# A change to a kernel

A Trainium2 kernel in raw Bass. Each change is traced through the code before it is run; then its result is given, and at the end why.

## The inputs

From the reference program:

~~~python
D_MODEL = 1024
BATCH = 1
SEQ = 256
DEPTH = 2
GLA_HEADS = 4
GLA_VW = D_MODEL // 2
GLA_DV = GLA_VW // GLA_HEADS
GLA_KW = GLA_VW // 2
GLA_DK = GLA_KW // GLA_HEADS
GLA_LORA = 16
GLA_TAU = 16.0
GLA_CHUNK = 64
RWKV_W = D_MODEL - GLA_VW
RWKV_HEAD = 64
RWKV_HEADS = RWKV_W // RWKV_HEAD
RWKV_W_LORA = 32
RWKV_A_LORA = 32
RWKV_G_LORA = 96
RWKV_LNX_EPS = 64e-5
ATT_HEADS = 8
ATT_HEAD = D_MODEL // ATT_HEADS
IDX_HEADS = 8
IDX_DIM = 64
TOPK_MAX = 256
Q_BLOCK = 128
ROPE_THETA = 10000.0
NEG = -1e30
PEER_HEADS = 8
PEER_DKEY = 128
PEER_NKEYS = 128
PEER_N_EXPERTS = PEER_NKEYS * PEER_NKEYS
PEER_TOPK = 16
PEER_TOKEN_BLOCK = 128
DN_ALPHA = (2 * DEPTH) ** 0.25
DN_BETA = (8 * DEPTH) ** -0.25
LN_EPS = 1e-5
N_EVEN = (DEPTH + 1) // 2
N_ODD = DEPTH // 2
GLA_SPLITS = (GLA_KW, GLA_KW, GLA_VW, GLA_VW, GLA_LORA)
RWKV_SPLITS = (RWKV_W, RWKV_W, RWKV_W, RWKV_W_LORA, RWKV_A_LORA, RWKV_G_LORA)
GLA_IN = sum(GLA_SPLITS)
RWKV_IN = sum(RWKV_SPLITS)
F32 = jnp.float32
def setup_inputs(seed=0):
    out = dict(first_inputs(seed))
    for name, value in second_inputs(seed + 1).items():
        if name != "x":
            out[name + "_2"] = value
    return out
def setup_inputs(seed=0):
    import zlib
    import numpy as np
    out = dict(_drawn_inputs(seed))
    spreads = {}
    factors = {'gla_a_b': 3.246,
     'rwkv_w2': 8.0,
     'rwkv_lnx_b': 2.705,
     'norm_mix_g_2': 3.392,
     'conv_b_2': 11.827,
     'conv_ln_g_2': 18.013,
     'conv_ln_b_2': 16.28,
     'hgrn_onorm_g_2': 8.0,
     'norm_xa_g_2': 8.0,
     'norm_mem_g_2': 7.655,
     'router_group_b_2': 64.0,
     'router_expert_b_2': 43.904,
     'final_norm_g_2': 7.858,
     'norm_ffn_g_2': 8.0,
     'router_group_w_2': 3.857,
     'router_expert_w_2': 3.713,
     'moe_w_gate_2': 3.492,
     'moe_w_up_2': 3.306,
     'moe_w_down_2': 3.3}
    for name, (base, spread) in spreads.items():
        noise = np.random.default_rng([zlib.crc32(name.encode()), seed]).standard_normal(out[name].shape)
        drawn = base * np.exp(spread * noise) if base else spread * noise
        out[name] = jnp.asarray(drawn.astype(out[name].dtype))
    for name, factor in factors.items():
        out[name] = (out[name] * factor).astype(out[name].dtype)
    return out
~~~

## The kernel

This version passes the check below. Parts that the changes do not touch are left out, as marked.

~~~python
from contextlib import ExitStack
import numpy as np
import concourse.bass as bass
from concourse import mybir
ALU = mybir.AluOpType
ACT = mybir.ActivationFunctionType
AXX = mybir.AxisListType.X
F32 = mybir.dt.float32
U32 = mybir.dt.uint32
I32 = mybir.dt.int32
F32R = mybir.dt.float32r
P = 128
T = 256
TT = T // P
D = 1024
KD = D // P
# ... lines 17 to 23 left out
RMS_EPS = 1e-6
NEG = -1e30
TAKEN = -3e38
NKEYS = 128
# ... lines 28 to 32 left out
JC = 2
TG = 32
JG = 8
PEER_SLOTS = NKEYS // JC
# ... lines 37 to 56 left out
for _name, _n in [("gla_w2", 256), ("w2", 512), ("a2", 512), ("g2", 512), ("router", KD * 36)]:
# ... lines 58 to 62 left out
for _name, _n in [("ident", 128), ("iota", 128),
# ... lines 64 to 66 left out
                  ("causal", 512), ("ones", 128)]:
    CONST[_name] = (_at, _n)
# ... lines 69 to 75 stand in the diff
SEQ = {}
_n = 0
for _i, _name in enumerate(FIX):
    SEQ[_name] = _n
    _n += 1
SEQ["moe"] = _n
# ... lines 82 to 111 left out
def two_blocks(nc, x, mem, consts, cols, rows, small, subk, wfix, peer, moe, gtab, ctab, kvtab, out):
# ... lines 113 to 128 left out
    arena = nc.alloc_sbuf_tensor("arena", [P, 23800], F32)
# ... lines 130 to 133 left out
    def A(off, *shape):
        n = 1
        for d in shape:
            n *= d
        v = arena[:, off:off + n]
        if len(shape) == 2:
            return v.rearrange("p (a b) -> p a b", a=shape[0])
        if len(shape) == 3:
            return v.rearrange("p (a b c) -> p a b c", a=shape[0], b=shape[1])
        return v
# ... lines 144 to 156 left out
    def bank(b, *shape):
        v = ps[:, b, :]
        n = 1
        for d in shape:
            n *= d
        v = v[:, 0:n] if shape else v
        if len(shape) == 2:
            return v.rearrange("p (a b) -> p a b", a=shape[0])
        if len(shape) == 3:
            return v.rearrange("p (a b c) -> p a b c", a=shape[0], b=shape[1])
        return v
# ... lines 168 to 176 left out
    def S(name):
        if name not in sems:
            sems[name] = nc.alloc_semaphore(name)
        return sems[name]
    full = [S(f"slot{s}_loaded") for s in range(NSLOT)]
    used = {"gqk": ("ein_mm", 2), "gsm": ("ein_mm", 4), "gv": ("ein_mm", 6), "gg": ("ein_mm", 8),
            "rr": ("ein_mm", 10), "rk": ("ein_mm", 12), "rv": ("ein_mm", 14),
            "eo0": ("eo_mm", 1), "eo1": ("eo_mm", 2),
            "oqi": ("odd_tensor", 1), "okv": ("odd_tensor", 2), "oq0": ("odd_tensor", 3), "oq1": ("odd_tensor", 4),
            "oo0": ("odd_tensor", 14), "oo1": ("odd_tensor", 15),
            "co": ("yc_mm", 1), "ho": ("yr_mm", 2), "mo0": ("mo_mm", 1), "mo1": ("mo_mm", 2),
            "xq0": ("xa_mm", 2), "xq1": ("xa_mm", 4), "xk0": ("memory_mm", 6), "xk1": ("memory_mm", 8),
            "xv0": ("memory_mm", 10), "xv1": ("memory_mm", 12), "xo0": ("xo_mm", 1), "xo1": ("xo_mm", 2)}
    for n, name in enumerate(["w2a", "w2g", "w2q", "w2f", "w2i", "w2gr", "w2gc0", "w2gc1", "w2gq0", "w2gq1"]):
        used[name] = ("in2_mm", 2 * n + 2)
# ... lines 192 to 198 stand in the diff
        ["xt0", "ct0", "xtp0", "xto", "oqt", "xtp1", "xt1", "mt", "xxt", "xft"])}
    EVEN_ACT = {step: n + 1 for n, step in enumerate(
        ["act_gz", "act_gz2", "gla_l", "gla_exp", "rw_small", "rw_sig", "rw_sig2", "rw_g", "rw_nrm", "rw_exp"])}
    EVEN_DVE = {step: n + 1 for n, step in enumerate(
        ["gla_z", "gla_b", "gla_qk", "rw_mix", "gla_state", "rw_free", "rw_sq", "rw_L", "rw_sq2", "rw_rk", "rw_tilde"])}
    ODD_PE = {"oin_mm": 1, "oi_mm": 5, "os_mm": 6, "ol_mm": 8, "opt_mm": 10, "oo_mm": 11, "oout_mm": 14}
# ... lines 205 to 211 stand in the diff
        ins.then_inc(S("dve_step"), 1)
        nc.vector.wait_ge(S("dve_step"), dve_steps[0])
    def pe_transpose_tokens(pe, src, use):
        for tt in range(TT):
# ... lines 216 to 220 left out
    def take_transposed(dve, dst, use, gain=None):
        for tt in range(TT):
            for q in range(2):
                g = 2 * tt + q
                dve.wait_ge(S("rows_turned"), ROWS_T[use] + g + 1)
                if gain is None:
                    dve.tensor_copy(dst[:, 4 * q:4 * q + 4, tt * P:(tt + 1) * P], bank(g, 4, P)).then_inc(S("rows_taken"), 1)
# ... lines 228 to 232 left out
    def pe_channels(pe, w, c0, n, rhs, b, o, kd=KD):
        for k in range(kd):
            last = pe.matmul(ps[0:n, b, o:o + T], w[:, k, c0:c0 + n], rhs[:, k, :], start=(k == 0), stop=(k == kd - 1))
        return last
    def pe_tokens(pe, w, c0, n, lhs, tt, b, kd=KD):
        for k in range(kd):
            last = pe.matmul(ps[:, b, 0:n], lhs[:, k, tt * P:(tt + 1) * P], w[:, k, c0:c0 + n],
                             start=(k == 0), stop=(k == kd - 1))
        return last
    def slot(name, cols_, kd=KD):
        return ring[:, SEQ[name] % NSLOT, 0:kd * cols_].rearrange("p (k n) -> p k n", k=kd)
    def layer_norm_rows(dve, key, n_parts, src, width, eps, tmp):
# ... lines 245 to 248 left out
        dve.tensor_scalar(tmp[:, :, 14:15], tmp[:, :, 13:14], eps, None, ALU.add).then_inc(S("variance"), 1)
        dve.wait_ge(S("deviation"), NORM[key])
# ... lines 251 to 253 left out
    def std_on_scalar(act, key, v):
        act.wait_ge(S("variance"), NORM[key])
        act.activation(v, v, ACT.Sqrt).then_inc(S("deviation"), 1)
    def dve_rms(dve, key, src, width, rs, tmp, dst):
        link(dve.tensor_tensor(tmp, src, src, ALU.mult))
        link(dve.tensor_reduce(rs, tmp, AXX, ALU.add))
        dve.tensor_scalar(rs, rs, 1.0 / width, RMS_EPS, ALU.mult, ALU.add).then_inc(S("variance"), 1)
        dve.wait_ge(S("deviation"), NORM[key])
        link(dve.reciprocal(rs, rs))
        return dve.tensor_tensor(dst, src, along(rs, width), ALU.mult)
# ... lines 264 to 312 left out
    def load_ln_rows(pool, name, free, count):
        pool.wait_ge(free, count)
        o = ROWS[name + "_g"][0]
        pool.dma_start(lnrow[:, :, :].rearrange("p a d -> p (a d)"),
                       rows[0:1, o:o + 2 * D].to_broadcast([P, 2 * D])).then_inc(S("lnrow_in"), 16)
# ... lines 318 to 321 left out
    def even_tensor(pe):
# ... lines 323 to 334 left out
        def pair_of_tiles(name):
            chunk_wait(pe, SEQ[name])
# ... lines 337 to 341 left out
        def two_token_tiles(name):
            chunk_wait(pe, SEQ[name])
            for tt in range(TT):
                pe_tokens(pe, slot(name, 512), 0, 512, xT, tt, turn()).then_inc(mm, 1)
        pair_of_tiles("gqk")
        chunk_wait(pe, SEQ["gsm"])
# ... lines 348 to 350 left out
        pe_channels(pe, w, 16, 32, xT, b, T).then_inc(mm, 1)
        b = turn()
        pe_channels(pe, w, 48, 32, xT, b, 0)
        pe_channels(pe, w, 80, 96, xT, b, T).then_inc(mm, 1)
# ... lines 355 to 364 left out
        for tt in range(TT):
# ... lines 366 to 387 left out
        for tt in range(TT):
# ... lines 389 to 411 left out
        for tt in range(TT):
# ... lines 413 to 416 left out
        for tt in range(TT):
# ... lines 418 to 430 left out
        for tt in range(TT):
# ... lines 432 to 533 left out
        for tt in range(TT):
# ... lines 535 to 547 left out
        for h in range(2):
            name = f"eo{h}"
            chunk_wait(pe, SEQ[name])
# ... lines 551 to 553 left out
    def even_scalar(act):
        mm, ev = S("ein_mm"), S("ein_ev")
        act.wait_ge(mm, 1)
        act.copy(gqT, bank(0, 2, T)).then_inc(ev, 1)
        act.wait_ge(mm, 2)
        act.copy(gkT, bank(1, 2, T)).then_inc(ev, 1)
# ... lines 560 to 562 left out
        act.copy(rsm[0:32, 0, 1:T + 1], ps[0:32, 2, T:2 * T]).then_inc(ev, 1)
        act.wait_ge(mm, 4)
        act.copy(rsm[0:32, 1, 1:T + 1], ps[0:32, 3, 0:T])
        act.copy(rsm[0:96, 2, 1:T + 1], ps[0:96, 3, T:2 * T]).then_inc(ev, 1)
# ... lines 567 to 572 left out
        for g in range(4, 6):
            act.wait_ge(mm, g + 1)
            act.copy(gv[:, g - 4, :], bank(g % 4)).then_inc(ev, 1)
# ... lines 576 to 583 left out
        for g in range(8, 14):
            act.wait_ge(mm, g + 1)
            n, h = (g - 8) // 2, g % 2
            act.copy(raw[n][:, 2 * h:2 * h + 2, 1:T + 1], bank(g % 4, 2, T)).then_inc(ev, 1)
# ... lines 588 to 600 left out
        for tt in range(TT):
# ... lines 602 to 611 left out
        act.wait_ge(S("variance"), NORM["gla"])
        act.activation(ms, ms, ACT.Sqrt).then_inc(S("deviation"), 1)
        mm, ea = S("rw_mm"), S("rw_ea")
        for i in range(4):
# ... lines 616 to 625 left out
            act.copy(vtok[:, :, i * P:(i + 1) * P], bank(1, 4, P)[:, 2:4]).then_inc(ea, 1)
# ... lines 627 to 642 left out
        act.wait_ge(S("variance"), NORM["lnx"])
        act.activation(lst[:, 1, :], lst[:, 1, :], ACT.Sqrt).then_inc(std, 1)
        std_on_scalar(act, "ln0", lnst[:, :, 14:15])
    def even_vector(dve):
# ... lines 647 to 675 left out
        def mix(n):
            name, dst = (("mu_r", r_), ("mu_k", k_), ("mu_v", v_))[n]
# ... lines 678 to 689 left out
        dve.sem_inc(S("even_vector"), 1)
# ... lines 691 to 703 left out
        dve.sem_inc(S("even_vector"), 1)
        mix(1)
        mix(2)
        for tt in range(TT):
# ... lines 708 to 710 left out
        dve.sem_inc(S("even_vector"), 1)
# ... lines 712 to 756 left out
        dve.tensor_scalar(ms, ms, 1.0 / P, LN_EPS, ALU.mult, ALU.add).then_inc(S("variance"), 1)
        dve.wait_ge(S("deviation"), NORM["gla"])
# ... lines 759 to 844 left out
        for tt in range(TT):
# ... lines 846 to 854 left out
        dve.tensor_scalar(lst[:, 1, :], lst[:, 1, :], 1.0 / 64, LNX_EPS, ALU.mult, ALU.add).then_inc(S("variance"), 1)
        v16 = vtok.rearrange("p a (h e) -> p (a h) e", e=64)
        link(dve.tensor_tensor(ysq.rearrange("p a (h e) -> p (a h) e", e=64), v16, along(bonus, 64), ALU.mult))
        dve.wait_ge(S("deviation"), NORM["lnx"])
# ... lines 859 to 875 left out
        dve.sem_inc(S("x_ready"), 1)
# ... lines 877 to 893 left out
    coef_hi, coef_lo = ([AR(o + 512 * m, JC, T) for o in (16384, 8192)] for m in range(2))
    v_hi, v_lo = ([AR(o + 1024 * m, D) for o in (14336, 10240, 12288, 17408)] for m in range(2))
    u_hi, u_lo = ([AR(o + 1024 * m, KD, P) for o in (8192, 17408)] +
# ... lines 897 to 927 stand in the diff
                for k in range(4):
# ... lines 929 to 962 stand in the diff
    h_stored = [S(f"h_stored{q}") for q in range(2)]
    block_in = [S(f"block{q}_loaded") for q in range(2)]
    def three_passes(pe, dst, lhs, rhs, start, stop, **kw):
        (lh, ll), (rh, rl_) = lhs, rhs
        pe.matmul(dst, lh, rh, start=start, stop=False, **kw)
        pe.matmul(dst, lh, rl_, start=False, stop=False, **kw)
        return pe.matmul(dst, ll, rh, start=False, stop=stop, **kw)
# ... lines 970 to 980 left out
    def peer_tensor(pe, l):
        pe.wait_ge(S("x_ready"), 2 * l + 1)
# ... lines 983 to 985 left out
        for name in (f"pq{l}0", f"pq{l}1"):
            chunk_wait(pe, SEQ[name])
            for h in range(2):
                for i in range(2):
                    last = pe_channels(pe, slot(name, 512), (2 * h + i) * P, P, xT, 4 + g, i * T)
# ... lines 991 to 994 left out
        for tt in range(TT):
            for c in range(2):
                q = slice(64 * c, 64 * c + 64)
                for h4 in range(2):
                    for h in range(4):
                        last = pe.matmul(ps[:, 4 * tt + 2 * c + h4, h * P:(h + 1) * P],
# ... lines 1001 to 1008 stand in the diff
                pe.wait_ge(S("h_gelu"), hb + c - 1)
            for j in range(JC):
                m = JC * (hb + c) + j
                pe.wait_ge(S("w1_lo"), m + 1)
                for k in range(KD):
                    last = three_passes(pe, ps[:, c % 2, j * T:(j + 1) * T],
                                        (u_hi[m % NB][:, k, :], u_lo[m % NB][:, k, :]),
                                        (xT_hi[:, k, :], xT_lo[:, k, :]), k == 0, k == KD - 1)
                last.then_inc(S("h_mm"), 1)
# ... lines 1018 to 1034 left out
        def experts_y(c):
            pe.wait_ge(S("coef"), hb + c + 1)
            for j in range(JC):
                m = JC * (hb + c) + j
                pe.wait_ge(S("w2_lo"), m + 1)
                for tt in range(TT):
                    q = slice(tt * P, (tt + 1) * P)
                    for h in range(2):
                        d = slice(512 * h, 512 * h + 512)
                        last = three_passes(pe, bank(4 + 2 * tt + h), (coef_hi[c % 2][:, j, q], coef_lo[c % 2][:, j, q]),
                                            (v_hi[m % NB][:, d], v_lo[m % NB][:, d]),
                                            c == 0 and j == 0, c == PEER_SLOTS - 1 and j == JC - 1)
                last.then_inc(S("y_mm"), 1)
        pe.wait_ge(S("psc_ev"), 8 * l + 8)
# ... lines 1049 to 1080 stand in the diff
                act.wait_ge(*u_loaded(l, c))
            if c >= 2:
                act.wait_ge(S("h_mm"), m - NB + 1)
            act.copy(u_hi[m % NB], u_raw(c, j)).then_inc(S("w1_hi"), 1)
        def gelu(c):
            q = c // BLOCK
            act.wait_ge(S("h_mm"), JC * (hb + c + 1))
            if c % BLOCK == 0 and q >= 2:
                act.wait_ge(h_stored[q % 2], 16 * (8 * l + q // 2))
            at = c % BLOCK * JC
            act.activation(h_out[q % 2][:, at:at + JC, :], bank(c % 2, JC, T), ACT.Gelu).then_inc(S("h_gelu"), 1)
            if c % BLOCK == BLOCK - 1:
                act.wait_ge(S("h_gelu"), hb + c + 1)
# ... lines 1094 to 1106 left out
        def split_v(c, j):
# ... lines 1108 to 1110 left out
            if c == 1:
                act.wait_ge(S("h_mm"), JC * (hb + PEER_SLOTS))
            if c >= 2:
                act.wait_ge(S("y_mm"), m - NB + 1)
            act.copy(v_hi[m % NB], v_raw(c, j)).then_inc(S("w2_hi"), 1)
        def round_coef(c):
            act.wait_ge(S("coef_full"), hb + c + 1)
            if c == 1:
                act.wait_ge(S("h_mm"), JC * (hb + PEER_SLOTS))
            if c >= 2:
                act.wait_ge(S("y_mm"), JC * (hb + c - 1))
            at = c % BLOCK * JC
            act.copy(coef_hi[c % 2], h_in[c // BLOCK % 2][:, at:at + JC, :]).then_inc(S("coef_hi"), 1)
        for c in range(2):
            for j in range(JC):
                split_u(c, j)
        for c in range(PEER_SLOTS):
            if c + 2 < PEER_SLOTS:
                split_u(c + 2, 0)
            if c == PEER_SLOTS - 1:
                split_v(0, 0)
                round_coef(0)
                split_v(0, 1)
# ... lines 1134 to 1153 stand in the diff
                dve.wait_ge(S("kv_stored"), 32)
            dve.tensor_tensor(xT_lo, xT[:, :, :], xT_hi.bitcast(F32), ALU.subtract).then_inc(S("x_split"), 1)
        def residue_u():
            nonlocal done
            for j in range(JC):
                m = JC * (hb + done) + j
                dve.wait_ge(S("w1_hi"), m + 1)
                dve.tensor_tensor(u_lo[m % NB], u_raw(done, j), u_hi[m % NB].bitcast(F32), ALU.subtract)\
                   .then_inc(S("w1_lo"), 1)
            done += 1
# ... lines 1164 to 1170 stand in the diff
            for r in range(2):
                q = slice(8 * r, 8 * r + 8)
# ... lines 1173 to 1179 left out
                if r == 0:
                    link(last)
                    for i in range(n):
# ... lines 1183 to 1203 stand in the diff
            w = slice(8 * tt, 8 * tt + 8)
            dve.wait_ge(S("sums"), TT * l + tt + 1)
# ... lines 1206 to 1211 left out
        known = done
# ... lines 1213 to 1221 left out
        for n in range(4):
            dve.wait_ge(S("key_picked"), 4 * l + n + 1)
            link(dve.tensor_reduce((slotI, slotJ)[n % 2][:, n // 2, :], oneh[n % 2], AXX, ALU.add))
# ... lines 1225 to 1237 stand in the diff
        dve.tensor_copy(GT, ps[:, 7, 0:T]).then_inc(S("slots_ready"), 1)
        dve.wait_ge(S("slots_ready"), 2 * l + 2)
        def one_hots(g):
            u, t8 = g % 2, slice(8 * g, 8 * g + 8)
            if g >= 2:
                dve.wait_ge(S("g_mm"), gb + g - 1)
# ... lines 1244 to 1250 stand in the diff
        while done < PEER_SLOTS:
            residue_u()
        def product(c):
# ... lines 1254 to 1256 left out
            at = c % BLOCK * JC
            h_ = h_in[b % 2][:, at:at + JC, :].rearrange("p j (c t) -> p j c t", t=TG)
            dve.tensor_tensor(h_, h_, g_in[b % 2][:, :, at:at + JC, :].rearrange("p c j t -> p j c t"), ALU.mult)\
               .then_inc(S("coef_full"), 1)
        def residue_v(c, j):
            m = JC * (hb + c) + j
            dve.wait_ge(S("w2_hi"), m + 1)
            dve.tensor_tensor(v_lo[m % NB], v_raw(c, j), v_hi[m % NB].bitcast(F32), ALU.subtract).then_inc(S("w2_lo"), 1)
        def residue_coef(c):
            at = c % BLOCK * JC
            dve.wait_ge(S("coef_hi"), hb + c + 1)
            dve.tensor_tensor(coef_lo[c % 2], h_in[c // BLOCK % 2][:, at:at + JC, :], coef_hi[c % 2].bitcast(F32),
                              ALU.subtract).then_inc(S("coef"), 1)
        for c in range(PEER_SLOTS):
            product(c)
# ... lines 1272 to 1277 stand in the diff
                xs = xtok[:, tt, 512 * h:512 * h + 512]
                last = dve.scalar_tensor_tensor(xs, xs, ALPHA, bank(4 + 2 * tt + h), ALU.mult, ALU.add)
        link(last)
        layer_norm_rows(dve, f"lnf{l}", TT, lambda i: xtok[:, i, :], D, LN_EPS, lnst2)
# ... lines 1282 to 1284 left out
        dve.sem_inc(S("x_ready"), 1)
    def load_peer(sp, l):
        hb, gb = PEER_SLOTS * l, GROUPS * l
        def load_u(c):
            if c >= 4:
                sp.wait_ge(S("w1_lo"), JC * (hb + c - 3))
# ... lines 1291 to 1295 left out
        def load_v(c):
            if c >= 8:
                sp.wait_ge(S("w2_lo"), JC * (hb + c - 7))
            elif c < 4:
                sp.wait_ge(S("w1_lo"), JC * (hb + PEER_SLOTS - 4 + c + 1))
# ... lines 1301 to 1303 left out
            else:
                sp.wait_ge(S("h_mm"), JC * (hb + PEER_SLOTS))
# ... lines 1306 to 1334 left out
        for tt in range(TT):
# ... lines 1336 to 1351 left out
    q_raw, qi_raw, kv_raw = A(0, TT, D), A(2048, TT, 512), A(3072, TT, 328)
    q_rot, rotA, rotB = A(3776, TT, D), A(5824, D), A(6848, D)
    qT, qi_rot, qiT = A(7872, 8, T), A(9920, TT, 512), A(10944, 4, T)
    k_rot, kT, ki_rot, kiT = A(11968, TT, P), A(12224, T), A(12480, TT, P), A(12736, T)
# ... lines 1356 to 1365 stand in the diff
        pe.wait_ge(S("rows_taken"), ROWS_T["xto"] + 4)
        for n, (name, w) in enumerate((("oqi", 512), ("okv", 328), ("oq0", 512), ("oq1", 512))):
            chunk_wait(pe, SEQ[name])
            for tt in range(TT):
                last = pe_tokens(pe, slot(name, w), 0, w, xT, tt, 2 * ((n + 2) % 4) + tt)
            last.then_inc(S("odd_tensor"), 1)
        pe.wait_ge(S("odd_vector"), ODD_DVE["oi_rot"])
        for tt in range(TT):
# ... lines 1374 to 1380 left out
        last.then_inc(S("odd_tensor"), 1)
        pe.wait_ge(S("odd_vector"), ODD_DVE["oi_ev"])
        pe.wait_ge(S("odd_scalar"), ODD_ACT["oin_ev"] + 3)
        for tt in range(TT):
# ... lines 1385 to 1388 left out
                                     qiT[q, i, tt * P:(tt + 1) * P], kiT[q, :], start=True, stop=True)
            last.then_inc(S("odd_tensor"), 1)
# ... lines 1391 to 1409 stand in the diff
                for st in range(tt + 1):
# ... lines 1411 to 1423 stand in the diff
            act.wait_ge(S("odd_tensor"), ODD_PE["oin_mm"] + n)
            for tt in range(TT):
                last = act.copy(dst[:, tt, :], ps[:, b + tt, 0:w])
            last.then_inc(S("odd_scalar"), 1)
        for tt in range(TT):
            act.wait_ge(S("odd_tensor"), ODD_PE["os_mm"] + tt)
# ... lines 1430 to 1438 stand in the diff
        def rotate(dst, src, n, half, cs, sn, dup=1):
            a = rotA[:, 0:2 * n * half].rearrange("p (h e) -> p h e", e=half)
# ... lines 1441 to 1444 left out
            for r in range(dup):
                d = dst[:, r * 2 * n * half:(r + 1) * 2 * n * half].rearrange("p (h e) -> p h e", e=half)
# ... lines 1447 to 1450 left out
        for tt in range(TT):
# ... lines 1452 to 1454 left out
        dve.sem_inc(S("odd_vector"), 1)
        link(dve.tensor_scalar(wis, kv_raw[:, :, 320:328], 8 ** -0.5 * 64 ** -0.5, None, ALU.mult))
        link(dve.tensor_scalar(negm, K("causal", TT, T), -1.0, -NEG, ALU.add, ALU.mult))
        dve.wait_ge(S("odd_tensor"), ODD_PE["oi_mm"])
# ... lines 1459 to 1461 left out
        dve.tensor_copy(kiT, ps[:, 6, T:2 * T]).then_inc(S("odd_vector"), 1)
        dve.wait_ge(S("odd_scalar"), ODD_ACT["oin_ev"] + 3)
        for tt in range(TT):
            rotate(q_rot[:, tt, :], q_raw[:, tt, :], 8, 64, cosa[:, tt, :], sina[:, tt, :])
        dve.sem_inc(S("odd_vector"), 1)
# ... lines 1467 to 1479 left out
        for r in range(NSEL // 8):
            for tt in range(TT):
                last = dve.max(m8[:, tt, :], score[:, tt, :])
            link(last)
            for tt in range(TT):
                last = dve.match_replace(score[:, tt, :], m8[:, tt, :], score[:, tt, :], TAKEN)
            link(last)
# ... lines 1487 to 1493 stand in the diff
                last = dve.scalar_tensor_tensor(logit[:, 2 * b:2 * b + 2, :], bank(4 * tt + b, 2, T), P ** -0.5,
                                                over(selm[:, tt, :], 1, 2), ALU.mult, ALU.add)
            link(last)
            link(dve.tensor_reduce(hmax, logit, AXX, ALU.max))
            dve.tensor_tensor(logit, logit, along(hmax, T), ALU.subtract).then_inc(S("odd_vector"), 1)
            dve.wait_ge(S("odd_scalar"), ODD_ACT["oexp"] + tt)
            link(dve.tensor_reduce(hsum, logit, AXX, ALU.add))
            link(dve.reciprocal(hsum, hsum))
            dve.tensor_tensor(logit, logit, along(hsum, T), ALU.mult).then_inc(S("odd_vector"), 1)
            dve.wait_ge(S("odd_tensor"), ODD_PE["opt_mm"] + 2 * tt)
            for st in range(tt + 1):
                for h4 in range(2):
                    last = dve.tensor_copy(pT[:, st, h4 * 512:(h4 + 1) * 512], bank(2 * st + h4))
            last.then_inc(S("odd_vector"), 1)
            dve.wait_ge(S("odd_tensor"), ODD_PE["oo_mm"] + 2 * tt)
# ... lines 1509 to 1511 left out
            last.then_inc(S("odd_vector"), 1)
        for h in range(2):
            dve.wait_ge(S("odd_tensor"), ODD_PE["oout_mm"] + h)
# ... lines 1515 to 1522 left out
        dve.sem_inc(S("x_ready"), 1)
# ... lines 1524 to 1554 left out
    def mix2_tensor(pe):
        pe.wait_ge(S("n1"), 1)
# ... lines 1557 to 1567 left out
        for name in IN2:
# ... lines 1569 to 1573 left out
            chunk_wait(pe, SEQ[name])
# ... lines 1575 to 1598 left out
        for tt in range(TT):
# ... lines 1600 to 1604 left out
        for tt in range(TT):
# ... lines 1606 to 1618 left out
        for tt in range(TT):
# ... lines 1620 to 1628 left out
        chunk_wait(pe, SEQ["co"])
        for tt in range(TT):
# ... lines 1631 to 1634 left out
        for tt in range(TT):
# ... lines 1636 to 1639 left out
        chunk_wait(pe, SEQ["ho"])
        for tt in range(TT):
# ... lines 1642 to 1647 left out
        for h in range(2):
            chunk_wait(pe, SEQ[f"mo{h}"])
# ... lines 1650 to 1652 left out
    def mix2_scalar(act):
        act.wait_ge(S("variance"), NORM["n1"])
        act.activation(rs2[:, 0, :], rs2[:, 0, :], ACT.Sqrt).then_inc(S("deviation"), 1)
# ... lines 1656 to 1661 left out
        for name in IN2:
            dst, fn = dsts[name]
            for h in range(2):
# ... lines 1665 to 1681 left out
                act.activation(o, i_, fn).then_inc(S("in2_ev"), 1)
# ... lines 1683 to 1693 left out
        act.wait_ge(S("variance"), NORM["ho"])
        act.activation(ms2, ms2, ACT.Sqrt).then_inc(S("deviation"), 1)
# ... lines 1696 to 1704 left out
    def mix2_vector(dve):
# ... lines 1706 to 1708 left out
        dve.sem_inc(S("lb_in"), 1)
# ... lines 1710 to 1712 left out
        dve.sem_inc(S("n1"), 1)
# ... lines 1714 to 1763 left out
        for tt in range(TT):
# ... lines 1765 to 1771 left out
        dve.sem_inc(S("cv"), 1)
        dve.wait_ge(S("cv_mm"), 2)
        for tt in range(TT):
# ... lines 1775 to 1799 left out
        for tt in range(TT):
# ... lines 1801 to 1809 left out
        for tt in range(TT):
# ... lines 1811 to 1823 left out
        dve.sem_inc(S("merged"), 1)
        take_transposed(dve, mT, "mt")
        add_to_x(dve, S("mo_mm"))
        dve.sem_inc(S("x_ready"), 1)
    def add_to_x(dve, done, counts=(1, 2)):
        for h in range(2):
            dve.wait_ge(done, counts[h])
# ... lines 1831 to 1839 left out
    def load_memory_kv(pool):
        pool.wait_ge(S("kv_stored"), 32)
        pool.wait_ge(S("x_ready"), 5)
        pool.dma_start(kxT, kvtab[0].rearrange("p (k t) -> p k t", k=KD)).then_inc(S("kv_in"), 16)
        pool.dma_start(vx, kvtab[1].rearrange("p (a d) -> p a d", a=TT)).then_inc(S("kv_in"), 16)
    def xa_tensor(pe):
        pe.wait_ge(S("nx"), 1)
# ... lines 1847 to 1850 left out
        for name in ("xq0", "xq1"):
            chunk_wait(pe, SEQ[name])
# ... lines 1853 to 1859 left out
        for tt in range(TT):
# ... lines 1861 to 1867 left out
        for tt in range(TT):
# ... lines 1869 to 1881 left out
        for h in range(2):
            chunk_wait(pe, SEQ[f"xo{h}"])
# ... lines 1884 to 1886 left out
    def xa_scalar(act):
        act.wait_ge(S("variance"), NORM["nx"])
        act.activation(rsx, rsx, ACT.Sqrt).then_inc(S("deviation"), 1)
        for g in range(4):
            act.wait_ge(S("xa_mm"), g + 1)
            act.copy(qxT[:, 2 * g:2 * g + 2, :], bank(4 + g, 2, T)).then_inc(S("xa_ev"), 1)
        act.wait_ge(S("xs"), 1)
        act.activation(sx, sx, ACT.Exp).then_inc(S("xexp"), 1)
    def xa_vector(dve):
        link(dve_rms(dve, "nx", xtok[:, :, :], D, rsx, sqx, xn[:, :, :]))
        dve.sem_inc(S("nx"), 1)
# ... lines 1898 to 1909 left out
        for tt in range(TT):
# ... lines 1911 to 1918 left out
        dve.sem_inc(S("x_ready"), 1)
# ... lines 1920 to 1935 left out
    cnt, upto, before, over_, nth = (A(R_AT + 456 + 32 * n, 32) for n in range(5))
# ... lines 1937 to 1977 left out
    def moe_tensor(pe):
        pe.wait_ge(S("nf"), 1)
        pe_transpose_tokens(pe, xn, "xft")
        pe.wait_ge(S("rows_taken"), ROWS_T["xft"] + 4)
        for tt in range(TT):
# ... lines 1983 to 2044 left out
    def moe_scalar(act):
        act.wait_ge(S("variance"), NORM["nf"])
        act.activation(rsm2[:, 0, :], rsm2[:, 0, :], ACT.Sqrt).then_inc(S("deviation"), 1)
        def split_hi(m):
# ... lines 2049 to 2053 left out
            act.copy(w_hi[m % NUNIT], unit_raw(m)).then_inc(S("mo_hi"), 1)
        def window_hi(b):
# ... lines 2056 to 2058 left out
            act.copy(x_hi_b, xs_hi[:, :, bass.ds(at, WINDOW)].bitcast(F32)).then_inc(S("mo_x_hi"), 1)
        act.wait_ge(S("nf"), 1)
        act.copy(xn_hi, xn[:, :, :]).then_inc(S("xn_hi"), 1)
# ... lines 2062 to 2071 left out
        act.wait_ge(S("xs_lo"), KD)
# ... lines 2073 to 2082 left out
        def hidden_hi(b):
# ... lines 2084 to 2086 left out
            act.copy(h_hi, bank(4)).then_inc(S("mo_h_hi"), 1)
        def take_rows(b):
# ... lines 2089 to 2091 left out
            act.copy(m_out, ps[:, 6:8, :].rearrange("p b n -> p (b n)")).then_inc(S("mo_out"), 1)
# ... lines 2093 to 2116 left out
        act.wait_ge(S("variance"), NORM["fn"])
        act.activation(rsm2[:, 1, :], rsm2[:, 1, :], ACT.Sqrt).then_inc(S("deviation"), 1)
    def moe_vector(dve):
        link(dve_rms(dve, "nf", xtok[:, :, :], D, rsm2[:, 0, :], sqm, xn[:, :, :]))
        dve.sem_inc(S("nf"), 1)
# ... lines 2122 to 2149 left out
        for tt in range(TT):
            last = dve.max(v8[:, tt, :], ing[:, tt, :])
        link(last)
        for tt in range(TT):
# ... lines 2154 to 2177 left out
        for tt in range(TT):
            last = dve.tensor_scalar(to_sorted[:, tt, :], iota512, pos[0][:, tt:tt + 1], None, ALU.is_equal)
        link(last)
        for tt in range(TT):
# ... lines 2182 to 2204 left out
        dve.wait_ge(S("xs_lo"), KD)
# ... lines 2206 to 2262 left out
        dve.sem_inc(S("out_ready"), 1)
    def moe_pool(pool):
        pool.wait_ge(S("x_ready"), 6)
# ... lines 2266 to 2269 left out
        pool.dma_start(lnrow[:, 0, :], rows[0:1, o:o + D].to_broadcast([P, D])).then_inc(S("fin_in"), 16)
# ... lines 2271 to 2277 left out
    def load_moe(sp):
# ... lines 2279 to 2282 left out
        def weights(kind, b):
            at = ("gate", "up", "down").index(kind)
            if b < NEXP:
                return moe[3 * b + at]
            return moe[bass.ds(spare[b - NEXP] * 3 + at, 1)].rearrange("a p s -> (a p) s")
# ... lines 2288 to 2305 left out
    def load_fixed(sp, first, last):
        for n in range(first, last):
            peer_done = [l for l in range(2) if 0 <= n - after_peer[l] < NSLOT]
            for l in peer_done:
                sp.wait_ge(S("w2_lo"), JC * (PEER_SLOTS * l + PEER_SLOTS - 6 + 2 * (n - after_peer[l])))
# ... lines 2311 to 2316 left out
    with block_ctx as block:
        @block.sync
        def _(sp):
            load_fixed(sp, 0, after_peer[0])
            load_peer(sp, 0)
            load_fixed(sp, after_peer[0], after_peer[1])
            load_peer(sp, 1)
            load_fixed(sp, after_peer[1], SEQ["moe"])
# ... lines 2325 to 2327 left out
        def _(pool):
            even_clear(pool)
            load_sub_keys(pool, 0)
            load_ln_rows(pool, "mix0", S("cat_ready"), 1)
            load_ln_rows(pool, "ffn0", S("x_ready"), 1)
# ... lines 2333 to 2341 stand in the diff
            mix2_pool(pool)
            load_memory_kv(pool)
# ... lines 2344 to 2372 left out
def kernel(**inputs):
# ... lines 2374 to 2443 left out
    kvtab = nc.dram_tensor("memory_keys_values", (2, P, KD * T), F32).ap()
# ... lines 2445 to 2448 left out
~~~

## The check

Each version is built for the chip and then run in the instruction-level simulator with its race detector on. The run must end, and the outputs must be finite and agree with the reference within bounds. A version can fail by a data race, a semaphore race, a deadlock, NaN or inf, wrong values, a read of memory that it has not written, or a refusal by the build. The simulator fills memory that was never written with NaN and refuses most reads of bytes that still belong to an earlier tile.

## Change 1, to the kernel above

~~~diff
--- before.py
+++ after.py
@@ -69,7 +69,7 @@
     _at += _n
 NCONST = _at
 FIX = ["gqk", "gsm", "gv", "gg", "rr", "rk", "rv", "eo0", "eo1", "pq00", "pq01",
-       "oqi", "okv", "oq0", "oq1", "oo0", "oo1", "pq10", "pq11", "xk0", "xk1", "xv0", "xv1",
+       "oqi", "okv", "oq0", "oq1", "xk0", "xk1", "xv0", "xv1", "oo0", "oo1", "pq10", "pq11",
        "w2a", "w2g", "w2q", "w2f", "w2i", "w2gr", "w2gc0", "w2gc1", "w2gq0", "w2gq1",
        "co", "ho", "mo0", "mo1", "xq0", "xq1", "xo0", "xo1"]
 SMALL_CHUNK = {"gsm": KD * 176, "okv": KD * 328}
@@ -192,7 +192,7 @@
     for l in range(2):
         used |= {f"pq{l}0": ("pq_mm", 4 * l + 2), f"pq{l}1": ("pq_mm", 4 * l + 4)}
     at_seq = {n: name for name, n in SEQ.items() if name in FIX}
-    before_peer, after_peer = (SEQ["pq01"], SEQ["xv1"]), (SEQ["oqi"], SEQ["w2a"])
+    before_peer, after_peer = (SEQ["pq01"], SEQ["pq11"]), (SEQ["oqi"], SEQ["w2a"])
     def chunk_wait(pe, n):
         pe.wait_ge(full[n % NSLOT], 16 * (n // NSLOT + 1))
     ROWS_T = {use: 4 * n for n, use in enumerate(
@@ -205,7 +205,7 @@
     ODD_ACT = {"oin_ev": 1, "os_ev": 5, "oexp": 7}
     ODD_DVE = {"oi_rot": 1, "oi_ev": 2, "oq_rot": 3, "olog": 4, "op": 5, "opt_ev": 6, "oo_ev": 7}
     NORM = {key: n + 1 for n, key in enumerate(
-        ["gla", "lnx", "ln0", "lnf0", "ln1", "nm", "lnf1", "n1", "lnc", "ho", "nx", "nf", "fn"])}
+        ["gla", "lnx", "ln0", "nm", "lnf0", "ln1", "lnf1", "n1", "lnc", "ho", "nx", "nf", "fn"])}
     dve_steps = [0]
     def link(ins):
         dve_steps[0] += 1
@@ -897,31 +897,31 @@
                   [ring_r[:, o + 1024 * m:o + 1024 * m + 1024].rearrange("p (k e) -> p k e", k=KD)
                    for o in (2 * SLOT, 2 * SLOT + 2048)] for m in range(2))
     xT_hi, xT_lo = AR(19456, KD, T), AR(21504, KD, T)
-    memtok, memT, kv_out = A(17152, TT, D), A(19456, KD, T), A(21504, 2048)
-    rsm_m = A(23680, TT)
-    def memory_tensor(pe):
-        pe.wait_ge(S("psc_ev"), 16)
+    memtok, memT, kv_out = A(21504, TT, D), A(19456, KD, T), A(21504, 2048)
+    mem_sq, rsm_m = A(9216, D), A(23712, TT)
+    def memory_turned(pe):
         pe.wait_ge(S("mem_normed"), 1)
+        pe.wait_ge(S("h_gelu"), PEER_SLOTS)
         for tt in range(TT):
             for q in range(2):
                 for k in range(4):
                     c = (4 * q + k) * P
                     last = pe.transpose(ps[:, 2 * tt + q, k * P:(k + 1) * P], memtok[:, tt, c:c + P], ident)
                 last.then_inc(S("memory_mm"), 1)
-        pe.wait_ge(S("memory_ev"), 4)
-        g = 0
-        for name in ("xk0", "xk1", "xv0", "xv1"):
+    def memory_group(pe, g):
+        name, h = ("xk0", "xk1", "xv0", "xv1")[g // 2], g % 2
+        b = 5 if g == 7 else 4 + g % 4
+        if h == 0:
             chunk_wait(pe, SEQ[name])
-            for h in range(2):
-                if name[1] == "v":
-                    last = pe_tokens(pe, slot(name, 512), 0, 512, memT, h, g)
-                else:
-                    for i in range(2):
-                        last = pe_channels(pe, slot(name, 512), (2 * h + i) * P, P, memT, g, i * T)
-                last.then_inc(S("memory_mm"), 1)
-                g += 1
-        pe.wait_ge(S("memory_ev"), 12)
-    def memory_scalar(act):
+        if g >= 4:
+            pe.wait_ge(S("memory_ev"), 4 + g - 3)
+        if name[1] == "v":
+            last = pe_tokens(pe, slot(name, 512), 0, 512, memT, h, b)
+        else:
+            for i in range(2):
+                last = pe_channels(pe, slot(name, 512), (2 * h + i) * P, P, memT, b, i * T)
+        last.then_inc(S("memory_mm"), 1)
+    def memory_taken(act):
         for tt in range(TT):
             for q in range(2):
                 act.wait_ge(S("memory_mm"), 2 * tt + q + 1)
@@ -929,34 +929,43 @@
                     last = act.activation(memT[:, 4 * q + k, tt * P:(tt + 1) * P], ps[:, 2 * tt + q, k * P:(k + 1) * P],
                                           ACT.Copy, scale=col("g_mem", 4 * q + k))
                 last.then_inc(S("memory_ev"), 1)
-        for g in range(8):
-            act.wait_ge(S("memory_mm"), 4 + g + 1)
-            if g < 4:
-                dst = kv_out[:, 512 * g:512 * g + 512]
-            else:
-                dst = kv_out.rearrange("p (a d) -> p a d", a=TT)[:, g % 2, 512 * (g // 2 - 2):512 * (g // 2 - 1)]
-            if g == 4:
-                act.wait_ge(S("kv_stored"), 16)
-            act.copy(dst, bank(g)).then_inc(S("memory_ev"), 1)
-            if g % 4 == 3:
-                act.wait_ge(S("memory_ev"), 4 + g + 1)
-                act.dma_start(kvtab[g // 4], kv_out).then_inc(S("kv_stored"), 16)
+    def take_memory_group(act, g):
+        b = 5 if g == 7 else 4 + g % 4
+        act.wait_ge(S("memory_mm"), 4 + g + 1)
+        if g < 4:
+            dst = kv_out[:, 512 * g:512 * g + 512]
+        else:
+            dst = kv_out.rearrange("p (a d) -> p a d", a=TT)[:, g % 2, 512 * (g // 2 - 2):512 * (g // 2 - 1)]
+        if g == 4:
+            act.wait_ge(S("kv_stored"), 16)
+        act.copy(dst, bank(b)).then_inc(S("memory_ev"), 1)
+        if g % 4 == 3:
+            act.wait_ge(S("memory_ev"), 4 + g + 1)
+            act.dma_start(kvtab[g // 4], kv_out).then_inc(S("kv_stored"), 16)
     def memory_vector(dve):
         dve.wait_ge(S("mem_in"), 16)
-        link(dve_rms(dve, "nm", memtok, D, rsm_m, A(4096, TT, D), memtok))
-        dve.sem_inc(S("mem_normed"), 1)
+        for tt in range(TT):
+            link(dve.tensor_tensor(mem_sq, memtok[:, tt, :], memtok[:, tt, :], ALU.mult))
+            link(dve.tensor_reduce(rsm_m[:, tt:tt + 1], mem_sq, AXX, ALU.add))
+        dve.tensor_scalar(rsm_m, rsm_m, 1.0 / D, RMS_EPS, ALU.mult, ALU.add).then_inc(S("variance"), 1)
+    def memory_scaled(dve):
+        dve.wait_ge(S("deviation"), NORM["nm"])
+        link(dve.reciprocal(rsm_m, rsm_m))
+        for tt in range(TT):
+            last = dve.tensor_scalar(memtok[:, tt, :], memtok[:, tt, :], rsm_m[:, tt:tt + 1], None, ALU.mult)
+        last.then_inc(S("mem_normed"), 1)
     def load_memory(pool):
-        pool.wait_ge(S("x_ready"), 3)
+        pool.wait_ge(S("h_mm"), JC * PEER_SLOTS)
         pool.dma_start(memtok, mem.rearrange("(a p) d -> p a d", p=P)).then_inc(S("mem_in"), 16)
     lnst2 = A(23680, TT, 16)
     GROUPS = T // 8
     SHARE = TG // 8
     BLOCK = JG // JC
     NB = 4
-    EXP_AT, SLOTS_AT, GATES_FROM = (23, 13), (28, 17), (30, 19)
-    GATES_TO = 60
-    def groups_at(l, c):
-        first, many = GATES_FROM[l], GATES_TO - GATES_FROM[l]
+    EXP_AT, SLOTS_AT, GATES_FROM, GATES_TO = 23, 28, 30, 60
+    MEMORY_AT = 20
+    def groups_at(c):
+        first, many = GATES_FROM, GATES_TO - GATES_FROM
         return [g for g in range(GROUPS) if first + g * many // GROUPS == c]
     half_full = [S(f"half{h}_loaded") for h in range(2 * NSLOT)]
     g_stored = [S(f"g_stored{q}") for q in range(2)]
@@ -1001,8 +1010,6 @@
                                          qTp[q, 4 * h4 + h, tt * P:(tt + 1) * P], skT[q, 4 * h4 + h, :],
                                          start=True, stop=True)
                     last.then_inc(S("psc_mm"), 1)
-        if l == 1:
-            memory_tensor(pe)
         hb, gb = PEER_SLOTS * l, GROUPS * l
         def experts_h(c):
             if c >= 2:
@@ -1049,32 +1056,28 @@
         pe.wait_ge(S("x_split"), l + 1)
         for c in range(PEER_SLOTS):
             experts_h(c)
-            if c == SLOTS_AT[l]:
+            if c == SLOTS_AT:
                 turn_slots()
-            for g in groups_at(l, c):
+            for g in groups_at(c):
                 gates(g)
         pe.wait_ge(S("g_ev"), gb + GROUPS)
         for c in range(PEER_SLOTS):
             experts_y(c)
+            if l == 0 and c == MEMORY_AT + 20:
+                memory_turned(pe)
     def peer_scalar(act, l):
         hb, gb = PEER_SLOTS * l, GROUPS * l
         def round_x():
             act.wait_ge(S("rows_taken"), ROWS_T[f"xtp{l}"] + 4)
             act.copy(xT_hi, xT[:, :, :]).then_inc(S("x_hi"), 1)
-        if l == 0:
-            round_x()
+        round_x()
         for g in range(4):
             act.wait_ge(S("pq_mm"), 4 * l + g + 1)
             act.copy(qTp[:, 2 * g:2 * g + 2, :], bank(4 + g, 2, T)).then_inc(S("pq_ev"), 1)
-        if l == 1:
-            std_on_scalar(act, "nm", rsm_m)
         for b in range(8):
             tt, c, h4 = b // 4, b // 2 % 2, b % 2
             act.wait_ge(S("psc_mm"), 8 * l + b + 1)
             act.copy(s_sb[:, tt, 8 * c + 4 * h4:8 * c + 4 * h4 + 4, :], bank(b, 4, P)).then_inc(S("psc_ev"), 1)
-        if l == 1:
-            memory_scalar(act)
-            round_x()
         def split_u(c, j):
             m = JC * (hb + c) + j
             if j == 0:
@@ -1134,20 +1137,24 @@
             gelu(c)
             if c + 2 < PEER_SLOTS:
                 split_u(c + 2, 1)
-            if c == EXP_AT[l]:
+            if c == EXP_AT:
                 act.wait_ge(S("gate_in"), l + 1)
                 act.activation(bv, bv, ACT.Exp).then_inc(S("gate_exp"), 1)
-            for g in groups_at(l, c):
+            for g in groups_at(c):
                 take_gates(g)
         for c in range(1, PEER_SLOTS):
             split_v(c, 0)
             round_coef(c)
             split_v(c, 1)
+            if l == 0 and c == MEMORY_AT + 5:
+                std_on_scalar(act, "nm", rsm_m)
+            if l == 0 and c == MEMORY_AT + 22:
+                memory_taken(act)
         std_on_scalar(act, f"lnf{l}", lnst2[:, :, 14:15])
     def peer_vector(dve, l):
         hb, gb = PEER_SLOTS * l, GROUPS * l
         take_transposed(dve, xT, f"xtp{l}")
-        done, spent, paced = 0, 0, False
+        done, spent = 0, 0
         def split_x():
             dve.wait_ge(S("x_hi"), l + 1)
             if l == 1:
@@ -1164,7 +1171,7 @@
         def between(work):
             nonlocal spent
             spent += work
-            if paced and spent >= 24:
+            if spent >= 24:
                 residue_u()
                 spent = 0
         def top16(src, vals, idx, n, work):
@@ -1183,21 +1190,12 @@
                         last = dve.match_replace(src(i), vals[:, i, q], src(i), TAKEN)
                         between(work)
                 link(last)
-        if l == 1:
-            memory_vector(dve)
-        else:
-            split_x()
-            paced = True
+        split_x()
         for tt in range(TT):
             dve.wait_ge(S("psc_ev"), 8 * l + 4 * tt + 4)
             w = slice(16 * tt, 16 * tt + 16)
             top16(lambda i: s_sb[:, tt, i, :], tv[:, w], ti[:, w], 16, 2)
             dve.sem_inc(S("keys_best"), 1)
-        if l == 1:
-            split_x()
-            paced = True
-            residue_u()
-            residue_u()
         link(dve.tensor_copy(tif, ti))
         between(6)
         for tt in range(TT):
@@ -1225,13 +1223,13 @@
             between(16)
             if n < 2:
                 mark(n + 2)
-        assert known - 1 <= EXP_AT[l] <= done, (known, done)
+        assert known - 1 <= EXP_AT <= done, (known, done)
         dve.wait_ge(S("gate_exp"), l + 1)
         link(dve.tensor_reduce(gsum, bv, AXX, ALU.add))
         link(dve.reciprocal(gsum, gsum))
         dve.tensor_tensor(slotG.rearrange("p a (h k) -> p (a h) k", h=8), bv, along(gsum, TOPK), ALU.mult)\
            .then_inc(S("slots_ready"), 1)
-        assert done - 2 <= SLOTS_AT[l] <= done, done
+        assert done - 2 <= SLOTS_AT <= done, done
         residue_u()
         dve.wait_ge(S("slots_mm"), l + 1)
         dve.tensor_copy(arena[:, 16384:16896], bank(6))
@@ -1244,7 +1242,7 @@
             dve.tensor_tensor(ohJ[u], over(K("iota"), 1, 8), along(JT[:, t8], P), ALU.is_equal).then_inc(S("g_j"), 1)
             dve.tensor_tensor(ohI[u], over(K("iota"), 1, 8), along(IT[:, t8], P), ALU.is_equal).then_inc(S("g_onehot"), 1)
         for c in range(PEER_SLOTS):
-            for g in groups_at(l, c):
+            for g in groups_at(c):
                 while done < min(c + 2, PEER_SLOTS):
                     residue_u()
                 one_hots(g)
@@ -1272,6 +1270,10 @@
             residue_v(c, 0)
             residue_coef(c)
             residue_v(c, 1)
+            if l == 0 and c == MEMORY_AT:
+                memory_vector(dve)
+            if l == 0 and c == MEMORY_AT + 10:
+                memory_scaled(dve)
         dve.wait_ge(S("y_mm"), JC * PEER_SLOTS * (l + 1))
         for tt in range(TT):
             for h in range(2):
@@ -1356,10 +1358,10 @@
     wis = A(12992, TT, 8)
     relu_s = A(13008, TT * 8, T)
     score, selm, negm = A(17104, TT, T), A(17616, TT, T), A(18128, TT, T)
-    logit, pT = A(18640, 8, T), A(20688, 2, 8 * P)
-    m8, hmax, hsum = A(22736, TT, 8), A(22752, 8), A(22760, 8)
+    logit, pT = A(3776, 8, T), A(5824, 2, 8 * P)
+    m8, hmax, hsum = A(18640, TT, 8), A(18656, 8), A(18664, 8)
     oT = A(0, 8, T)
-    lnst3 = A(22800, TT, 16)
+    lnst3 = A(18672, TT, 16)
     def odd_tensor(pe):
         pe.wait_ge(S("x_ready"), 2)
         pe_transpose_tokens(pe, xtok, "xto")
@@ -1391,19 +1393,22 @@
         pe.wait_ge(S("odd_scalar"), ODD_ACT["os_ev"] + 1)
         pe.wait_ge(S("odd_vector"), ODD_DVE["oq_rot"])
         pe_transpose_tokens(pe, q_rot, "oqt")
+        for g in range(4):
+            memory_group(pe, g)
         pe.wait_ge(S("rows_taken"), ROWS_T["oqt"] + 4)
-        for tt in range(TT):
+        def logits(tt):
             for h in range(8):
                 last = pe.matmul(ps[:, 4 * tt + h // 2, (h % 2) * T:(h % 2 + 1) * T], qT[:, h, tt * P:(tt + 1) * P], kT,
                                  start=True, stop=True)
             last.then_inc(S("odd_tensor"), 1)
-        for tt in range(TT):
+        def turn_weights(tt):
             pe.wait_ge(S("odd_vector"), ODD_DVE["op"] + 4 * tt)
             for st in range(tt + 1):
                 for h in range(8):
                     last = pe.transpose(ps[:, 2 * st + h // 4, (h % 4) * P:(h % 4 + 1) * P],
                                         logit[:, h, st * P:(st + 1) * P], ident)
             last.then_inc(S("odd_tensor"), 1)
+        def attend(tt):
             pe.wait_ge(S("odd_vector"), ODD_DVE["opt_ev"] + 4 * tt)
             for h4 in range(2):
                 b = (2, 3)[h4] if tt == 0 else h4
@@ -1411,13 +1416,27 @@
                     last = pe.matmul(ps[:, b, :], kv_raw[:, st, P:2 * P], pT[:, st, h4 * 512:(h4 + 1) * 512],
                                      start=(st == 0), stop=(st == tt))
             last.then_inc(S("odd_tensor"), 1)
-        pe.wait_ge(S("odd_vector"), ODD_DVE["oo_ev"] + 4)
-        for h in range(2):
-            name = f"oo{h}"
-            chunk_wait(pe, SEQ[name])
-            for tt in range(TT):
-                last = pe_tokens(pe, slot(name, 512), 0, 512, oT, tt, 4 + 2 * h + tt)
-            last.then_inc(S("odd_tensor"), 1)
+        def project(tt):
+            pe.wait_ge(S("odd_vector"), ODD_DVE["oo_ev"] + 4 * tt)
+            for h in range(2):
+                chunk_wait(pe, SEQ[f"oo{h}"])
+                last = pe_tokens(pe, slot(f"oo{h}", 512), 0, 512, oT, tt, 4 + 2 * h + tt)
+                if tt == 1:
+                    last.then_inc(S("odd_tensor"), 1)
+        logits(0)
+        for g in range(4, 7):
+            memory_group(pe, g)
+        pe.wait_ge(S("memory_ev"), 4 + 7)
+        logits(1)
+        turn_weights(0)
+        attend(0)
+        pe.wait_ge(S("odd_vector"), ODD_DVE["olog"] + 4)
+        project(0)
+        memory_group(pe, 7)
+        turn_weights(1)
+        attend(1)
+        pe.wait_ge(S("memory_ev"), 4 + 8)
+        project(1)
     def odd_scalar(act):
         for n, (dst, b, w) in enumerate(((qi_raw, 4, 512), (kv_raw, 6, 328), (q_raw[:, :, 0:512], 0, 512),
                                          (q_raw[:, :, 512:1024], 2, 512))):
@@ -1430,9 +1449,16 @@
             for b in range(4):
                 last = act.activation(relu_s[:, 8 * tt + 2 * b:8 * tt + 2 * b + 2, :], bank(4 * tt + b, 2, T), ACT.Relu)
             last.then_inc(S("odd_scalar"), 1)
-        for tt in range(TT):
+        def weights(tt):
             act.wait_ge(S("odd_vector"), ODD_DVE["olog"] + 4 * tt)
             act.activation(logit, logit, ACT.Exp).then_inc(S("odd_scalar"), 1)
+        for g in range(5):
+            take_memory_group(act, g)
+        weights(0)
+        take_memory_group(act, 5)
+        take_memory_group(act, 6)
+        weights(1)
+        take_memory_group(act, 7)
         std_on_scalar(act, "ln1", lnst3[:, :, 14:15])
     def odd_vector(dve):
         take_transposed(dve, xT, "xto")
@@ -1487,7 +1513,7 @@
         link(dve.scalar_tensor_tensor(selm, score, TAKEN / 2, K("causal", TT, T), ALU.is_le, ALU.mult))
         link(dve.tensor_scalar(selm, selm, -1.0, -NEG, ALU.add, ALU.mult))
         for tt in range(TT):
-            dve.wait_ge(S("odd_tensor"), ODD_PE["ol_mm"] + 1)
+            dve.wait_ge(S("odd_tensor"), ODD_PE["ol_mm"] + tt)
             if tt > 0:
                 dve.wait_ge(S("odd_tensor"), ODD_PE["opt_mm"] + 2 * (tt - 1))
             for b in range(4):
@@ -2333,9 +2359,9 @@
             select_pool(pool, 0)
             gate_one_hots(pool, 0)
             load_sub_keys(pool, 1)
+            load_memory(pool)
             load_ln_rows(pool, "mix1", S("x_ready"), 2)
             load_ln_rows(pool, "ffn1", S("x_ready"), 3)
-            load_memory(pool)
             select_pool(pool, 1)
             gate_one_hots(pool, 1)
             load_second(pool)
~~~

### Trace

**Step 1. The hunks in order.**
- `FIX`: xk0..xv1 move ahead of oo0, oo1, pq10, pq11. `before_peer[1]` becomes pq11. This touches the ring slots.
- `NORM`: nm moves before lnf0. Semaphores `variance` and `deviation`.
- Arena: memtok to 21504, new mem_sq at 9216, rsm_m to 23712. `memory_tensor` and `memory_scalar` split into `memory_turned`, `memory_group`, `memory_taken` and `take_memory_group`. Banks 0-3, then 4-7; semaphores `memory_mm`, `memory_ev`, `kv_stored`.
- `memory_vector` is split, and `load_memory` waits on `h_mm`. EXP_AT, SLOTS_AT and the gate constants become scalars.
- The peer functions lose the l == 1 branches; memory steps enter the second loop of layer 0.
- Odd layer: logit, pT, m8, hmax, hsum and lnst3 move. PE and ScalarE orders are interleaved with the memory groups. The VectorE wait becomes `ol_mm + tt`.
- Pool: `load_memory` moves before the mix1 rows.

**Step 2. Sequence numbers.** oqi..oq1 remain 11..14. Now xk0..xv1 = 15..18, oo0 = 19, oo1 = 20, pq10 = 21, pq11 = 22, w2a = 23. So `before_peer` = (10, 22) and `after_peer` = (11, 23), numerically as before. The u tiles at `2 * SLOT` fit NSLOT = 4. Then oo0 follows xk0 in slot 3, oo1 follows xk1 in slot 0, pq10 follows xv0, and pq11 follows xv1.

Do the `used` counts still hold? `memory_turned` gives `memory_mm` 1..4, and group g gives 5+g. xk0's last reader is g=1 (6), xk1's g=3 (8), xv0's g=5 (10), xv1's g=7 (12). These match the table. `odd_tensor` runs: inputs 1-4, oi 5, os 6-7, logits(0) 8, logits(1) 9, turn 10, attend 11, project(0) nothing, turn 12, attend 13, project(1) 14 and 15. oo0 is last read at 14 and oo1 at 15, again matching.

Could the loader cycle? oo0 and oo1 need `memory_mm` 6 and 8, both before project(0). pq11 needs 12, given by group 7 after project(0); nothing in the odd layer needs pq11. No cycle. Lines 1291-1295 and 2311-2316 are left out.

**Step 3. Memory load in layer 0.** memtok is 21504..23552, exactly xT_lo. The pool waits `S("h_mm"), JC * PEER_SLOTS` = 128, the last first-layer increment of `experts_h`, so every reader of xT_lo is finished. The Trainium skill's TensorE page states that matmuls start and complete in program order, so the count covers the earlier ones.

mem_sq is 9216..10240. Around it: coef_hi[1] 8192..8704, coef_lo[1] 8704..9216, first v tile above at 10240. In the first pass u_lo[0] lay there; `mem_in` follows `h_mm` 128, so it is dead. rsm_m 23712..23714 begins where lnst2 (32 floats from 23680) ends and is under 23800. Placements of h_in and g_in are left out; two of 2048 floats each would fill 0..8192.

Pool order: `load_sub_keys(pool, 1)` comes first and its wait is left out. It preceded the `x_ready` 2 wait before, but that alone does not show what it waits for.

**Step 4. VectorE chain.** Each square and reduce is linked; the mean step increments `variance`. Order of VectorE: gla, lnx, ln0, nm (c=20), lnf0, ln1, lnf1, which is the new list. ScalarE takes nm at c=25, before lnf0. In `memory_scaled` the reciprocal is linked before rsm_m serves as a [P,1] scalar, so the stale-scalar hazard in the skill's VectorE page is met by a semaphore.

Deadlock? ScalarE at c=25 has waited for `coef_full` 26, so VectorE has passed c=20. VectorE at c=30 needs `deviation` 4, which ScalarE gives after c=25 without needing anything from VectorE beyond c=25. PE after c=40 waits `mem_normed`, set after VectorE's c=30. ScalarE at c=42 waits `memory_mm` 4; it has already needed `y_mm` for c=40, and PE turns the memory next. All progress.

**Step 5. Banks of the turn.** Transposes write banks 0-3; `experts_y` accumulates in 4-7. Banks 0 and 1 were read by Gelu: `pe.wait_ge(S("h_gelu"), PEER_SLOTS)`. Any gate bank is covered by `pe.wait_ge(S("g_ev"), gb + GROUPS)` before the loop. memT 19456..21504 replaces xT_hi, dead after `h_mm`; v's last tile ends at 19456. The next writer of banks 0-3 waits `x_ready` 2, which follows lnf0's `deviation`, issued by ScalarE after `memory_taken` on a strict FIFO queue.

**Step 6. Odd arena.** score..lnst3 end at 18704, below memT. logit 3776..5824 lies exactly on q_rot; pT 5824..7872 on rotA and rotB; qT begins at 7872, and kv_raw ends at 3728. First logit write waits `odd_tensor` 8, after the oqt transposes on PE, so q_rot has been read. rotA and rotB belong to VectorE, finished before. kv_out covers memtok, whose transposes precede `memory_mm` 5. Clean.

**Step 7. memT without the old wait.** The `memory_ev` 4 wait before group 0 is gone. Is it replaced? PE has waited `ODD_ACT["os_ev"] + 1`, an increment by ScalarE instructions behind `memory_taken` on the FIFO, so memT is complete.

**Step 8. Interleaving by numbers.**
- Groups 0-3 write banks 4-7. The relu reads of those banks end at `odd_scalar` 6, waited for.
- logits(0) writes 0-3 after `rows_taken`.
- Groups 4, 5, 6 wait `memory_ev` 5, 6, 7, meaning groups 0, 1, 2 have left banks 4, 5, 6.
- `memory_ev` 11 means all seven taken; logits(1) writes 4-7.

ScalarE: takes 0..4 (g=4 after `kv_stored` 16, whose DMA it issued at g=3), weights(0) on `odd_vector` 4, which needs only logits(0), then 5 and 6. Hence PE's wait on 11 is met.

Then turn(0) on `odd_vector` 5 into banks 0-1; attend(0) on 6 into 2-3. VectorE tt=1 waits 9 and 10, reads banks 4-7, increments to 8 on the subtract. PE waits `olog + 4` = 8, so banks 4-7 are free. project(0) fills banks 4 and 6, group 7 bank 5. weights(1) needs 8, then take 7 drains bank 5. turn(1) waits 9 and uses 0-3, with banks 2-3 released by `odd_vector` 7. attend(1) waits 10. `memory_ev` 12 releases bank 5; project(1) fills 5 and 7. VectorE's final adds read banks 4,5 at 14 while PE may write 7: different banks.

oT: project(0) reads columns 0..127 after `odd_vector` 7. Lines 1509-1511, which write oT, are left out.

**Step 9. Layer 1 peer.** `round_x` overwrites memT; ScalarE already waited `memory_mm` 12. split_x waits `kv_stored` 32 before xT_lo covers kv_out. psc and s_sb then run as in layer 0, whose pace and assertions now serve both layers, giving the same `done` counts. u tiles in slot 2 are written after ScalarE's `pq_mm` 8, beyond pq11's last matmul.

**Step 10. Weighing.** No fault stands in the printed lines. What remains open is the hidden wait in `load_sub_keys(pool, 1)`, which would deadlock if tied to `x_ready` 2, and hidden arena placements near 9216. The riskiest new access is group 7 and project sharing banks 4-7 with logits(1); it is closed by `pe.wait_ge(S("odd_vector"), ODD_DVE["olog"] + 4)` and by `pe.wait_ge(S("memory_ev"), 4 + 8)`. The forecast is a pass.

Verdict before the run: it passes the check (chance of passing: 86 in 100).

### Result

The version passed the check. It also gave the right result on a Trainium2 chip.

## Why change 1 passed

A near version failed with a data race:

~~~text
RaceCondition: Single-core race (core 0)
WRITE(rounded_52) without proper synchronization with prior op READ(arena) that updates kv_stored to 32, but this WRITE only waited on kv_stored >= 16. The prior op is SDMA packets on HWDGE queue of Activation (qActDynamicHW) engines 0,1,2,3,4,5,6,7,8,9,10,11,12,13,14,15 (#30 on engine 0).
Prior Instruction I-2785 : ACT DMACopy wait:S[memory_ev]>=12 out=[dt.float32@memory_keys_values_set+262144:[[2048, 128], [1, 2048]]] in=[dt.float32@arena_set+21504:[[23800, 128], [1, 2048]]] queue=qActDynamicHW mode=Copy oob_is_err=True cce_op=AluOpType.bypass single_packet=False ant_dge_precooked=True  update:S[kv_stored]+=16
[cut]
~~~

From that version to this one:

~~~diff
--- before.py
+++ after.py
@@ -1158,4 +1158,6 @@
         def split_x():
             dve.wait_ge(S("x_hi"), l + 1)
+            if l == 1:
+                dve.wait_ge(S("kv_stored"), 32)
             dve.tensor_tensor(xT_lo, xT[:, :, :], xT_hi.bitcast(F32), ALU.subtract).then_inc(S("x_split"), 1)
         def residue_u():
~~~

The tightest overlap is arena 21504..23552. It holds `memtok`, then `kv_out`, then layer 1's `xT_lo`.

Group 7 starts the second store: after `act.wait_ge(S("memory_ev"), 4 + g + 1)`, which is 12, `act.dma_start(kvtab[g // 4], kv_out)` brings `kv_stored` to 32. ScalarE does not wait for it. It goes on to layer 1, where `round_x` writes `xT_hi` at 19456, outside that range. VectorE's `split_x()` then writes `xT_lo` over the DMA's source. Only `if l == 1: dve.wait_ge(S("kv_stored"), 32)` orders that write after the read; the 16 awaited at g == 4 covers the first store alone. The same wait stood in the kernel before the change.

The near version lacks exactly these two lines. Its message names the DMA waiting `memory_ev` >= 12, reading `arena_set+21504` for 2048 floats per partition into `memory_keys_values_set+262144`, the second half. The conflicting `rounded_52` write is likely `xT_lo`; the message prints no writing instruction. The rule comes from the code's overlap and the message; the Trainium skill's DMA page agrees that the full completion count shows that the data has landed. The near version on a chip: not run.

The trace in hindsight. The forecast was right. Step 9 decided it: "split_x waits `kv_stored` 32 before xT_lo covers kv_out" is the line the near version lacks. Step 10 ranked the bank sharing of group 7 as riskiest instead; that sharing is closed as it says.

Step 1 is false in "The peer functions lose the l == 1 branches": one stays, the `if l == 1:` in `split_x`, which step 9 relies on. It is also loose on "the gate constants": only `GATES_FROM` becomes a scalar, since `GATES_TO = 60` was one already. The recounted sequence, semaphore, bank and arena numbers agree.

The pass settles, for the simulated run, the doubt about the `load_sub_keys(pool, 1)` wait and the arena placements near 9216. Step 2's NSLOT = 4, step 3's places for `h_in` and `g_in`, and step 8's final adds rested on left-out lines.

To carry over. When a DMA store from a reused arena range is moved earlier in a kernel, find the next writer of that range on every engine and check that something orders it after that store itself, such as a wait, its own or one on another engine that it has waited for since, for that store's own completion count, not an earlier one's.
